# A change to a kernel

A Trainium2 kernel in Tile. Each change is traced through the code before it is run; then its result is given, and at the end why.

## The inputs

From the reference program:

~~~python
D_MODEL = 2048
BATCH = 1
SEQ = 256
DEPTH = 1
RMS_EPS = 1e-6
RWKV_WIDTH = D_MODEL // 2
RWKV_HEAD = 64
RWKV_HEADS = RWKV_WIDTH // RWKV_HEAD
DECAY_RANK = 64
AAA_RANK = 64
GATE_RANK = 160
RWKV_GN_EPS = 64e-5
S5_WIDTH = D_MODEL // 2
S5_GROUP = 16
S5_GROUPS = S5_WIDTH // S5_GROUP
S5_STATE = 64
DT_MIN = 1e-3
DT_MAX = 1e-1
N_GROUPS = 4
EXPERTS_PER_GROUP = 8
N_EXPERTS = N_GROUPS * EXPERTS_PER_GROUP
TOP_K_INNER = 2
D_EXPERT = D_MODEL // 4
RWKV_SPLITS = [RWKV_WIDTH, 2 * RWKV_WIDTH, 3 * RWKV_WIDTH, 3 * RWKV_WIDTH + DECAY_RANK, 3 * RWKV_WIDTH + DECAY_RANK + AAA_RANK]
RWKV_COLS = 3 * RWKV_WIDTH + DECAY_RANK + AAA_RANK + GATE_RANK
IN_SPLITS = [RWKV_COLS, RWKV_COLS + S5_WIDTH, RWKV_COLS + S5_WIDTH + D_MODEL]
IN_COLS = RWKV_COLS + S5_WIDTH + 2 * D_MODEL
kernel_name = "hybrid_rwkv7_s5_hmoe_block"
~~~

The reference program's inputs, by name, type and shape:

~~~text
x: float32 [1, 256, 2048]
norm_mix_g: float32 [1, 2048]
w_in: float32 [1, 2048, 8480]
rwkv_mu: float32 [1, 3360]
rwkv_w0: float32 [1, 1024]
rwkv_w_up: float32 [1, 64, 1024]
rwkv_a0: float32 [1, 1024]
rwkv_a_up: float32 [1, 64, 1024]
rwkv_g_up: float32 [1, 160, 1024]
rwkv_k_k: float32 [1, 1024]
rwkv_k_a: float32 [1, 1024]
rwkv_r_k: float32 [1, 16, 64]
rwkv_ln_w: float32 [1, 1024]
rwkv_ln_b: float32 [1, 1024]
rwkv_w_out: float32 [1, 1024, 2048]
s5_lam_re: float32 [1, 64, 64]
s5_lam_im: float32 [1, 64, 64]
s5_log_step: float32 [1, 64]
s5_b_re: float32 [1, 64, 64, 16]
s5_b_im: float32 [1, 64, 64, 16]
s5_c_re: float32 [1, 64, 16, 64]
s5_c_im: float32 [1, 64, 16, 64]
s5_d: float32 [1, 1024]
s5_w_glu_v: float32 [1, 1024, 2048]
s5_w_glu_g: float32 [1, 1024, 2048]
w_out: float32 [1, 2048, 2048]
norm_ffn_g: float32 [1, 2048]
router_group_w: float32 [1, 2048, 4]
router_group_b: float32 [1, 4]
router_expert_w: float32 [1, 2048, 32]
router_expert_b: float32 [1, 32]
moe_w_gate: float32 [1, 32, 2048, 512]
moe_w_up: float32 [1, 32, 2048, 512]
moe_w_down: float32 [1, 32, 512, 2048]
norm_final_g: float32 [2048]
~~~

## The kernel

This version passes the check below. Parts that the changes do not touch are left out, as marked.

~~~python
import math
from contextlib import ExitStack
import concourse.bass as bass
import concourse.tile as tile
from concourse import mybir
from concourse.masks import make_identity
from concourse._compat import with_exitstack
F32 = mybir.dt.float32
F32R = mybir.dt.float32r
I32 = mybir.dt.int32
AF = mybir.ActivationFunctionType
OP = mybir.AluOpType
AX = mybir.AxisListType
PSUM = bass.MemoryType.PSUM
DRAM = bass.MemoryType.DRAM
T = 256
D = 2048
W = 1024
NE = 32
CAP = 32
RMS_EPS = 1e-6
GN_EPS = 64e-5
C0 = math.exp(-0.5)
MAGIC = 12582912.0
TWO_PI = 2.0 * math.pi
PC = {}
# ... lines 27 to 31 left out
NPC = _o
class Timeline:
    LAT = 0.12
    def __init__(self):
        self.clk = dict.fromkeys(("pe", "dve", "act", "pool", "dma"), 0.0)
        self.wr, self.rd, self.base, self.ring = {}, {}, {}, {}
        self.table = self.rec = None
    def place(self, tag, bufs, t):
        r = self.ring.setdefault(tag, [])
        r.append(t.tensor.name)
        if len(r) > bufs:
            old = r.pop(0)
            self.base[r[-1]] = max([0.0] + [e for d in (self.wr, self.rd) for e, _ in d.get(old, {}).values()])
        return t
    def _cells(self, ap):
        row, n = ap.ap[0]
        row = row or 1 << 30
        p, c = divmod(ap.offset, row)
        ext = sum(st * (k - 1) for st, k in ap.ap[1:])
        nm = ap.tensor.name
        if nm not in self.wr:
            self.wr[nm], self.rd[nm] = {}, {}
        return nm, [(q, x) for q in range(p // 32, (p + n - 1) // 32 + 1) for x in range(c // 32, (c + ext) // 32 + 1)]
    def late(self, aps, d):
        for ap in aps:
            nm, cells = self._cells(ap)
            w = self.wr[nm]
            w.update((x, (w[x][0] + d, "dma")) for x in cells)
    def stamp(self, ap, t):
        nm, cells = self._cells(ap)
        self.wr[nm].update(dict.fromkeys(cells, (t, "dma")))
    def data(self, op):
        eng, t = op.eng, 0.0
        for a in op.ins:
            nm, cells = self._cells(a)
            w = self.wr[nm]
            for x in cells:
                if x in w:
                    t = max(t, w[x][0] + (op.own if w[x][1] == eng else self.LAT))
        for a in op.outs:
            nm, cells = self._cells(a)
            t = max(t, self.base.get(nm, 0.0) + self.LAT)
            for d in (self.wr[nm], self.rd[nm]):
                for x in cells:
                    if x in d and d[x][1] != eng:
                        t = max(t, d[x][0] + self.LAT)
        return t
    def emit(self, op):
        if op.eng is None:
            return op.f()
        c = op.cost
        if op.fn not in (None, AF.Copy, AF.Identity, AF.Square, AF.Abs, self.table):
            self.table = op.fn
            c += 1.28
# ... lines 86 to 96 left out
    def do(self, op):
        if self.rec is None:
            return self.emit(op)
        self.rec.append(op)
class Op:
    def __init__(self, eng, f, cost=0.0, outs=(), ins=(), own=0.0, fn=None, dma=False):
        self.eng, self.f, self.cost, self.outs, self.ins, self.own, self.fn, self.dma = eng, f, cost, outs, ins, own, fn, dma
class Paced:
    def __init__(self, eng, kind, tl):
        self._e, self._k, self._tl = eng, kind, tl
    def __getattr__(self, name):
        f = getattr(self._e, name)
        def g(*a, **k):
            aps = [x for x in a if hasattr(x, "tensor")]
            outs = [k[n] for n in ("out", "accum_out") if k.get(n) is not None]
            if "out" not in k:
                outs.append(aps.pop(0))
            ins = aps + [x for n, x in k.items() if n not in ("out", "accum_out") and hasattr(x, "tensor")]
            n = 1
            for d in outs[-1].shape[1:]:
                n *= d
            own, fn = 0.0, None
            if self._k == "pe":
                if name == "transpose":
                    c = 0.85e-3 * n
                else:
                    r, w = k["rhs"], k["lhsT"]
                    c = 0.42e-3 * n if r.dtype == F32R else 1.68e-3 * max(n, 64)
                    if w.shape[1] <= 64:
                        c *= 0.5 if w.shape[1] == 64 else 0.3
            elif self._k == "act":
                own = 0.1
                c = 0.085 + n * 0.84e-3 + 0.08 * sum(hasattr(k.get(x), "tensor") for x in ("scale", "bias"))
                fn = next((x for x in list(a) + list(k.values()) if isinstance(x, AF)), None)
            elif name == "dma_start":
                c = 1.0
            else:
                fast = name in ("tensor_scalar", "tensor_copy", "memset")
                c = 0.07 + n * (0.52e-3 if fast else 6.3e-3 if name == "reciprocal" else 1.04e-3)
                own = 0.1
            return self._tl.do(Op(self._k, lambda: f(*a, **k), c, outs, ins, own, fn, name == "dma_start"))
        return g
class Stream:
    def __init__(self, gen, tl, prio=0.0):
        self.gen, self.tl, self.prio, self.q, self.live, self.t = gen, tl, prio, [], True, None
    def head(self):
        while True:
            while self.q and self.q[0].eng is None:
                self.q.pop(0).f()
            if self.q or not self.live:
                return self.q[0] if self.q else None
            self.tl.rec, self.t = self.q, None
            try:
                d = next(self.gen)
            except StopIteration:
                d, self.live = None, False
            self.tl.rec = None
            if isinstance(d, str) and not self.q:
                return None
    def run(self):
        n = 1
        while self.q[0].eng == "pe" and n < len(self.q) and self.q[n].eng == "pe":
            n += 1
        return n
    def start(self):
        if self.t is None:
            self.t = max(self.tl.data(o) for o in self.q[:self.run()])
        return max(self.t, self.tl.clk[self.q[0].eng])
    def go(self):
        for _ in range(self.run()):
            self.tl.emit(self.q.pop(0))
        self.t = None
_BLOCKS = (["u%d" % j for j in range(8)] + ["lora", "xg"] + [c + str(j) for c in "rkv" for j in range(8)] +
           ["ga%d" % j for j in range(16)] + ["gb%d" % j for j in range(16)])
@with_exitstack
def hybrid_block(ctx: ExitStack, tc: tile.TileContext, x, win, win32, par, lora, gup, sb, sc, wglu, wro, wout,
                 rw, rb, mgu, md, fing, out):
    nc = tc.nc
    ctx.enter_context(tc.manual_schedule())
    cp = ctx.enter_context(tc.tile_pool(name="cp", bufs=1))
    ar = ctx.enter_context(tc.tile_pool(name="ar", bufs=1))
    psA = ctx.enter_context(ExitStack())
    pm = psA.enter_context(tc.tile_pool(name="pm", bufs=1, space=PSUM))
    sf = psA.enter_context(tc.tile_pool(name="sf", bufs=1))
    sw = psA.enter_context(tc.tile_pool(name="sw", bufs=1))
    pools = [sf]
    dr = ctx.enter_context(tc.tile_pool(name="dr", bufs=1, space=DRAM))
    cnt = [0]
    NA, NB, NW, NX = 18, 3, 2, 4
    live = [0]
    tl = Timeline()
    clk = tl.clk
    act, dve, pe, pool = (Paced(e, n, tl) for e, n in ((nc.scalar, "act"), (nc.vector, "dve"), (nc.tensor, "pe"),
                                                       (nc.gpsimd, "pool")))
    def slot(name, dtype=F32):
        cnt[0] += 1
        live[0] += 1
        assert live[0] <= NA, name
        return ar.tile([128, 2048], dtype, tag="a", bufs=NA, name=f"{name}_{cnt[0]}")
    def half(name, dtype=F32):
        cnt[0] += 1
        return ar.tile([128, 1024], dtype, tag="b", bufs=NB + 1, name=f"{name}_{cnt[0]}")
    def ctl(f):
        tl.do(Op(None, f))
    def free(n=1):
        def f():
            live[0] -= n
        ctl(f)
    def room(n):
        return live[0] + n <= NA
    def stile(shape, tag, bufs=2, dtype=F32):
        cnt[0] += 1
        return pools[0].tile(shape, dtype, tag=tag, bufs=bufs, name=f"{tag}_{cnt[0]}")
    halves = []
    rkv = lambda hf: ["%s%d" % (c, 4 * hf + j) for c in "rkv" for j in range(4)]
    blocks = lambda c, n: ["%s%d" % (c, j) for j in range(n)]
    r0, r1, gb_ = rkv(0), rkv(1), blocks("gb", 16)
    ORDER = (["u0","u1","lora"]+r0[:4]+["u2"]+r0[4:8]+["u3"]+r0[8:]+["u4","xg","w32","u5"]+gb_[:5]+["u6"]+gb_[5:8]+["u7"]+r1+gb_[8:]+blocks("ga",16) + blocks("glu", 16) + blocks("ro", 8))
    for n in ORDER:
        if n == "w32":
            halves.append((win32, 512))
            continue
        w = wglu[int(n[3:])] if n[:3] == "glu" else wro[int(n[2:])] if n[:2] == "ro" else win[_BLOCKS.index(n)]
        halves += [(w[:, 0:1024], 1024), (w[:, 1024:2048], 1024)]
    for n in range(4):
        for kh in range(8):
            halves.append((wout[kh * 256:(kh + 1) * 256, n * 512:(n + 1) * 512].rearrange("(k p) c -> p k c", p=128), 1024))
    etiles = []
    for e in range(NE + 1):
        if e < NE:
            etiles += [mgu[e, t] for t in range(8)]
        if e:
            etiles += [md[e - 1, k * 128:(k + 1) * 128, :] for k in range(4)]
    class Experts:
        def __init__(self):
            self.n = self.pos = self.spare = self.more = 0
            self.t, self.used = {}, []
        def issue(self, upto=10 ** 6, spare=0):
            while self.n < min(upto, len(etiles)) and (self.more or room(1 + spare)):
                x_ = self.more > 0
                if x_:
                    self.more -= 1
                    t = pools[0].tile([128, 2048], F32, tag="wx", bufs=NX, name=f"wx{self.n}")
                else:
                    t = slot("wt")
                nc.sync.dma_start(t, etiles[self.n])
                self.t[self.n] = (t, x_)
                self.n += 1
        def next(self):
            self.issue(self.pos + 1)
            self.pos += 1
            t, x_ = self.t.pop(self.pos - 1)
            self.used.append(x_)
            return t
        def done(self):
            self.more += sum(self.used)
            free(len(self.used) - sum(self.used))
            self.used = []
            self.issue(spare=self.spare)
    xw = Experts()
    class Halves:
        def __init__(self):
            self.pos = self.nd = self.nh = self.ok = self.used = 0
            self.raw, self.hi, self.lo, self.free = {}, {}, {}, []
        def load(self, upto):
            while self.nd < min(upto, len(halves)):
                src, w = halves[self.nd]
                t = half("wr")
                d = t[:, :w] if len(src.shape) == 2 else t.rearrange("p (k c) -> p k c", k=2)
                nc.sync.dma_start(d, src)
                self.raw[self.nd] = t
                clk["dma"] = max(clk["dma"], self.free[self.nd - NB] if self.nd >= NB else 6.0) + 1.5
                tl.stamp(t, clk["dma"] + 2.0)
                self.nd += 1
        def make(self, n, tag):
            w = halves[n][1]
            t = tl.place(tag, NW + 1, sw.tile([128, 1024], F32R, tag=tag, bufs=NW + 1, name=f"{tag}{n}"))
            if w < 1024:
                pool.memset(t[:, w:w + 128].bitcast(F32), 0.0)
            return t, w
        def split(self, n):
# ... lines 278 to 280 left out
            act.copy(t[:, :w], raw[:, :w])
            self.hi[n] = t
            t, w = self.make(n, "wl")
            dve.tensor_tensor(t[:, :w], raw[:, :w], self.hi[n].bitcast(F32)[:, :w], op=OP.subtract)
            self.lo[n] = t
            self.nh += 1
            def f():
                self.free.append(clk["dve"])
                self.ok += 1
            ctl(f)
        def splits(self):
            while self.nh < len(halves):
                while self.nh > self.used + NW:
                    yield "wait"
                self.split(self.nh)
                yield
        def upto(self, n):
            while self.nh < min(n, len(halves)):
                self.split(self.nh)
        def next(self):
            self.pos += 1
            return self.hi.pop(self.pos - 1), self.lo.pop(self.pos - 1)
        def done(self):
            def f():
                self.used += 1
            ctl(f)
    def split(hi, lo, src):
        act.copy(hi, src)
        dve.tensor_tensor(lo, src, hi.bitcast(F32), op=OP.subtract)
    hv = Halves()
    def mm3(ps, w, a, start, stop):
        for i, (x_, y_) in enumerate(((0, 0), (0, 1), (1, 0))):
            pe.matmul(ps, lhsT=w[x_], rhs=a[y_], start=start and i == 0, stop=stop and i == 2)
    xt = [slot("x") for _ in range(2)]
    for i in range(2):
        for h in range(2):
            nc.sync.dma_start(xt[i][:, h * 1024:(h + 1) * 1024], x[i * 128:(i + 1) * 128, h * 1024:(h + 1) * 1024])
    hv.load(NB - 1)
    prm = cp.tile([128, NPC], F32, name="prm")
    nc.gpsimd.dma_start(prm, par)
    def P(n, j=0, w=1):
        return prm[:, PC[n] + j:PC[n] + j + w]
    ident = cp.tile([128, 128], F32, name="ident")
    make_identity(nc, ident)
    jp = half("jp")[:, :128]
    pool.iota(jp, pattern=[[1, 128]], base=0, channel_multiplier=-1, allow_small_or_imprecise_dtypes=True)
    iot = cp.tile([128, T], F32, name="iot")
    pool.iota(iot, pattern=[[1, T]], base=0, channel_multiplier=0, allow_small_or_imprecise_dtypes=True)
    mask = cp.tile([128, 2, 128], F32, name="mask")
    dve.tensor_scalar(mask[:, 0], jp, 0.0, None, op0=OP.is_gt)
    dve.tensor_scalar(mask[:, 1], jp, 0.0, None, op0=OP.is_ge)
    bones = sf.tile([128, 128], F32, name="bones")
# ... lines 333 to 335 left out
    hsel = sf.tile([128, 4, 8], F32, name="hsel")
# ... lines 337 to 340 left out
    hsel_t = sf.tile([8, 4, 128], F32, name="hsel_t")
    cst = cp.tile([128, 8], F32, name="cst")
    for i, v in enumerate((RMS_EPS, GN_EPS, MAGIC, math.pi / 2, 1.0)):
        dve.memset(cst[:, i:i + 1], v)
    act.activation(cst[:, 5:6], cst[:, 0:1], AF.Sqrt)
    c_rms, c_gn, c_magic, c_hpi = (cst[:, i:i + 1] for i in range(4))
    def pmm():
        cnt[0] += 1
        return tl.place("mm", 2, pm.tile([128, 512], F32, tag="mm", bufs=2, name=f"mm_{cnt[0]}"))
    def ps5():
        cnt[0] += 1
        return tl.place("s5", 3, pm.tile([128, 512], F32, tag="s5", bufs=3, name=f"s5_{cnt[0]}"))
    def psd():
        cnt[0] += 1
        return tl.place("sd", 3, pm.tile([128, 512], F32, tag="sd", bufs=3, name=f"sd_{cnt[0]}"))
    hT = [[slot("hT", F32R) for _ in range(2)] for _ in range(2)]
    def hk(k):
        return [t[k // 8][:, (k % 8) * 256:(k % 8 + 1) * 256] for t in hT]
    ps = psd()
    for b in range(4):
        pe.transpose(ps[:8, b * 128:(b + 1) * 128], hsel[:, b], ident)
    dve.tensor_copy(hsel_t.rearrange("p a b -> p (a b)"), ps[:8])
    def rstd(ss, eps_ap, scale):
        r = stile([128, 1], "rs", 4)
        act.activation(r, ss, AF.Sqrt, bias=eps_ap, scale=scale)
        dve.reciprocal(r, r)
        return r
    dvd = sf.tile([128, 64], F32, name="dvd")
# ... lines 369 to 373 left out
    at = lambda k: banks[k // 4 * 2 + k % 2][:, k // 2 % 2 * T:(k // 2 % 2 + 1) * T]
    xs = [slot("sq") for _ in range(2)]
    for i in range(2):
        ss = stile([128, 4], "ss", 2)
        for h in range(2):
            act.activation(xs[i][:, h * 1024:(h + 1) * 1024], xt[i][:, h * 1024:(h + 1) * 1024], AF.Square,
                           accum_out=ss[:, h:h + 1])
            if h == 0:
                dve.tensor_scalar(ss[:, 2:3], ss[:, 0:1], 1.0 / D, RMS_EPS, op0=OP.mult, op1=OP.add)
        r = ss[:, 3:4]
        act.activation(r, ss[:, 1:2], AF.Sqrt, bias=ss[:, 2:3], scale=1.0 / D)
        dve.reciprocal(r, r)
        for g in range(4):
            cs = slice(g * 512, (g + 1) * 512)
            if i and g % 2:
                act.activation(xs[i][:, cs], xt[i][:, cs], AF.Copy, scale=r)
            else:
                dve.tensor_scalar(xs[i][:, cs], xt[i][:, cs], r, None, op0=OP.mult)
        for k in range(16):
            pe.transpose(at(k)[:, i * 128:(i + 1) * 128],
                         xs[i][:, k * 128:(k + 1) * 128], ident)
    for k in range(16):
        if k % 8 == 0:
            hv.upto(k // 8 + 1)
        ps = at(k)
        hi, lo = hk(k)
        act.activation(hi, ps, AF.Copy, scale=P("mixg", k))
        dve.scalar_tensor_tensor(lo, ps, P("mixg", k), hi.bitcast(F32), op0=OP.mult, op1=OP.subtract)
    del xt, xs
    free(4)
    done = set()
    evs, out_ = [], [0]
    def evac(f):
        out_[0] += 1
        ctl(lambda: evs.append(f))
    def evacs():
        def f():
            out_[0] -= 1
        while True:
            if evs:
                evs.pop(0)()
                ctl(f)
                yield
            else:
                yield "wait"
    def finish(*names):
        ctl(lambda: done.update(names))
    def block(acts, ps, ncol=128):
        n, h = len(acts), 8 if ncol == 128 else 16
        for k in range(n):
            if k % h == 0:
                while hv.ok <= hv.pos:
                    yield "wait"
                w = hv.next()
            o = k % h * ncol
            mm3(ps[:, :T], [t[:, o:o + 128] for t in w], acts[k], k == 0, k == n - 1)
# ... lines 430 to 434 left out
    def s5():
# ... lines 436 to 501 left out
        def load_b(kb):
            Bt[kb] = ring[:, 1536 + kb % 2 * 256:1792 + kb % 2 * 256].rearrange("p (a m) -> p a m", a=2)
            pool.dma_start(Bt[kb], sb[:, kb * 256:(kb + 1) * 256].rearrange("p (a m) -> p a m", a=2))
        load_b(0)
        def tables(q):
            E = ring[:, q % 3 * 512:q % 3 * 512 + 512].rearrange("p (a t) -> p a t", a=2)
            act.activation(E[:, 0], iot, AF.Copy, scale=c["fh"][:, q:q + 1])
            act.activation(E[:, 1], iot, AF.Identity, scale=c["f"][:, q:q + 1], bias=c_magic)
            dve.scalar_tensor_tensor(E[:, 0], E[:, 1], MAGIC, E[:, 0], op0=OP.subtract, op1=OP.subtract)
            dve.scalar_tensor_tensor(E[:, 0], iot, c["fl"][:, q:q + 1], E[:, 0], op0=OP.mult, op1=OP.subtract)
            act.activation(E[:, 1], E[:, 0], AF.Identity, bias=c_magic)
            dve.scalar_tensor_tensor(E[:, 0], E[:, 1], MAGIC, E[:, 0], op0=OP.subtract, op1=OP.subtract)
            act.activation(E[:, 1], E[:, 0], AF.Sin, scale=-TWO_PI)
            act.activation(E[:, 0], E[:, 0], AF.Abs)
            act.activation(E[:, 0], E[:, 0], AF.Sin, bias=c_hpi, scale=-TWO_PI)
            return E
        def u_of(kb):
            return St["u"][:, kb * T:(kb + 1) * T]
        def bu_of(q):
            kb, qi = divmod(q, 4)
            bu = ps5()
            if qi == 0 and kb < 7:
                load_b(kb + 1)
            for a in range(2):
                pe.matmul(bu[:, a * T:(a + 1) * T], lhsT=Bt[kb][32 * qi:32 * qi + 32, a],
                          rhs=u_of(kb)[32 * qi:32 * qi + 32], start=True, stop=True)
            return bu
        def out_of(q, pA, pB, yp):
            qi = q % 4
            for i, (cv, r) in enumerate(((CRv, pA[:, :T]), (CRv, pB[:, T:]), (CINv, pB[:, :T]), (CINv, pA[:, T:]))):
                pe.matmul(yp[32 * qi:32 * qi + 32, :T], lhsT=cv[:, q], rhs=r, start=(i == 0), stop=(i == 3))
        def skip_of(kb, yp):
            dve.scalar_tensor_tensor(u_of(kb), u_of(kb), P("sd", kb), yp[:, :T], op0=OP.mult, op1=OP.add)
        Es, bus, prods, yps = {}, {}, {}, {}
        at = dict.fromkeys(("tab", "bu", "mul", "prod", "out"), 0)
        def step(n):
            def f():
                at[n] += 1
            ctl(f)
        def tabs():
            for q in range(32):
                while q > at["prod"] + 2:
                    yield "wait"
                Es[q] = tables(q)
                step("tab")
                yield
# ... lines 548 to 600 left out
    def s5_part(n):
        while "s5" not in St:
            yield "wait"
        yield from St["s5"][n]
    def need(n=1):
        while not room(n):
            yield "wait"
    def rwkv(hf):
# ... lines 609 to 615 left out
        RK, VB = St["rk", hf], St["vb", hf]
# ... lines 617 to 623 left out
        KS = slot("KS")
# ... lines 625 to 639 left out
        SA = slot("SA")
# ... lines 641 to 655 left out
        PI = slot("PI")
        PP, IP = (PI[:, i * 1024:(i + 1) * 1024].rearrange("p (m t) -> p m t", m=8) for i in range(2))
# ... lines 658 to 669 left out
        act.activation(PP, IP, AF.Exp, scale=-C0)
        yield
        act.activation(IP, IP, AF.Exp, scale=C0)
        sfac = stile([128, 4], "sfac")
        act.activation(sfac, fac, AF.Exp, scale=-C0)
        act.activation(mid, mid, AF.Exp, scale=C0)
# ... lines 676 to 683 left out
        AR = slot("AR")
# ... lines 685 to 688 left out
        BK = slot("BK")
# ... lines 690 to 707 left out
        TM = slot("TM")
# ... lines 709 to 715 left out
        VT = [TM[:, 0:512], TM[:, 512:1024]]
        BT, KT = TM[:, 1024:1536], TM[:, 1536:2048]
# ... lines 718 to 731 left out
        def scores(dst, c, which, mk):
            pss = [psd(), psd()]
            for x, (b, ki, a) in enumerate(which):
                for hp in range(2):
                    pr = slice(64 * hp, 64 * hp + 64)
                    o = ki * 1024 + (2 * b + c) * 128
                    pe.matmul(pss[hp][:, x * 128:x * 128 + 128], lhsT=BK[pr, o:o + 128], rhs=ar4[pr, 2 * b + c, a],
                              start=True, stop=True)
            yield
            for hp in range(2):
                dve.tensor_mul(dst[hp].rearrange("p (x t) -> p x t", x=4), pss[hp].rearrange("p (x t) -> p x t", x=4),
                               mask[:, mk:mk + 1].to_broadcast([128, 4, 128]))
        def strict(dst, ki, c):
            yield from scores([dst[:, hp * 512:(hp + 1) * 512] for hp in range(2)], c, [(b, ki, 0) for b in B4], 0)
            yield
        def upto(dst, c):
            for bh in range(2):
                yield from scores([dst[:, (hp * 2 + bh) * 512:(hp * 2 + bh + 1) * 512] for hp in range(2)], c,
                       [(2 * bh + b2, ki, 1) for b2 in range(2) for ki in range(2)], 1)
                yield
        yield
        yield from need()
        AB = slot("AB")
        for c in range(2):
            yield from strict(AB[:, c * 1024:(c + 1) * 1024], 0, c)
        ad = dr.tile([16, 4, 32, 32], F32, tag="ad", bufs=2, name=f"ad{hf}")
        td = dr.tile([64, 1024], F32, tag="td", bufs=2, name=f"td{hf}")
# ... lines 759 to 765 left out
        A_, TT = ts_[:, :1024], ts_[:, 1024:1536]
# ... lines 767 to 788 left out
        TL = ug[:, 1536:].rearrange("p (m t) -> p m t", m=16)
# ... lines 790 to 792 left out
        YY = v_
        pool.memset(Sb, 0.0)
        yield
        for c in range(2):
            m_of = lambda h: (c * 2 + h % 2) * 4 + h // 2
            mat = lambda X, h: X[:, m_of(h) * 128:(m_of(h) + 1) * 128]
            KA = half("KA")
# ... lines 800 to 802 left out
            R = slot("R")
# ... lines 804 to 900 left out
    def heads():
        yield from rwkv(0)
        yield from rwkv(1)
    def shift(dst, ps, mcol, M=128):
        mu = P("mu", mcol)[:M]
        act.activation(dst, ps[:M, :T], AF.Copy, scale=om_mu[:M, mcol:mcol + 1])
        dve.scalar_tensor_tensor(dst[:, 1:], ps[:M, :T - 1], mu, dst[:, 1:], op0=OP.mult, op1=OP.add)
    sg = [[None, None], [None, None]]
    sgd = dr.tile([2, 128, 2048], F32, name="sgd")
    sgj = lambda i, j: sg[i][j // 8][:, (j % 8) * T:(j % 8 + 1) * T]
    def front():
        St["u"] = slot("u")
        St["lw"] = sf.tile([128, T], F32, name="lw")
        St["xg1"] = sf.tile([128, T], F32, name="xg1")
        St["xg2"] = sf.tile([32, T], F32, name="xg2")
        LORA = {"lora": ("lw", 24, AF.Tanh, 128, 64), "xg": ("xg1", 25, AF.Sigmoid, 128, 128),
# ... lines 917 to 939 left out
        def places(n):
            if n in ("r0", "r4"):
                return [("rk", int(n[1:]) // 4), ("vb", int(n[1:]) // 4)]
            return ["sg"] if n[0] == "g" and int(n[2:]) % 8 == 0 else []
# ... lines 944 to 959 left out
            def put(j, pv, pg):
                tg = stile([128, T], "tg")
                act.activation(tg, pg[:, :T], AF.Sigmoid)
                dve.tensor_mul(sgj(1, j), sgj(1, j), tg)
                dve.tensor_mul(sgj(1, j), sgj(1, j), pv[:, :T])
# ... lines 965 to 994 left out
        Y = (slot("Yh", F32R), slot("Yl", F32R))
# ... lines 996 to 1005 left out
        def put_mix(j, ps):
            tg = stile([128, T], "tg")
            dve.tensor_mul(tg, sgj(0, j), ps[:, :T])
            dve.tensor_add(tg, tg, sgj(1, j))
            split(*St["mix"](j), tg)
# ... lines 1011 to 1022 left out
    B_W, B_E, B_S, B_R, B_P, B_Q = 0.5, 0.4, 0.0, 0.5, 0.4, 0.2
# ... lines 1024 to 1029 left out
        for x_ in s5s:
            x_.prio = B_P if behind else B_S
        first = {}
        for x_ in streams:
# ... lines 1034 to 1050 left out
    def A(i, c, w=512):
        return acc[c // 1024][:, i, c % 1024:c % 1024 + w]
    xn = [[slot("xn", F32R) for _ in range(2)] for _ in range(2)]
    rt = slot("rt")
    rwt = rt[:, :576].rearrange("p (k e) -> p k e", k=16)
    nc.gpsimd.dma_start(rwt, rw)
    rbt = cp.tile([128, 36], F32, name="rbt")
    nc.gpsimd.dma_start(rbt, rb.to_broadcast([128, 36]))
    dve.tensor_mul(rwt, rwt, P("ffng", 0, 16)[:, :, None].to_broadcast([128, 16, 36]))
    ssp = cp.tile([128, 2, 4], F32, name="ssp")
    pl = psd()
    def after(n, pss):
        xT = [rt[:, 576 + 512 * i:1088 + 512 * i] for i in range(2)]
        pts = [None, None]
        for i in range(2):
            a = A(i, n * 512)
            dve.tensor_add(a, a, pss[i])
            act.activation(xT[i], a, AF.Square, accum_out=ssp[:, i, n:n + 1])
        yield
        if n < 3:
# ... lines 1071 to 1079 left out
        for i in range(2):
            for j in range(4):
                pe.matmul(pl[:, i * 36:(i + 1) * 36], lhsT=xT[i][:, j * 128:(j + 1) * 128], rhs=rwt[:, 4 * n + j],
                          start=(n == 0 and i == 0 and j == 0), stop=(n == 3 and j == 3), skip_group_check=True)
        yield
        for i in range(2):
            cs = slice(n * 512, (n + 1) * 512)
            split(xn[i][0][:, cs], xn[i][1][:, cs], A(i, n * 512))
    prev = iter(())
    for n in range(4):
        pss = [pmm(), pmm()] if n % 2 else [ps5(), ps5()]
        for kh in range(8):
            hv.upto(hv.pos + NW + 1)
            w = hv.next()
            next(prev, None)
            if kh % 3 == 2:
                xw.issue(xw.n + 1)
            for i in range(2):
                for kk in range(2):
                    k = 2 * kh + kk
                    a = [t[:, i * 128:(i + 1) * 128] for t in mix(k)]
                    wk = [t[:, kk * 512:(kk + 1) * 512] for t in w]
                    for x_, y_ in ((0, 0), (0, 1), (1, 0)):
                        pe.matmul(pss[i], lhsT=a[x_], rhs=wk[y_], start=(k == 0 and x_ + y_ == 0),
                                  stop=(k == 15 and x_ == 1))
        prev = after(n, pss)
    for _ in range(4):
        next(prev)
    free(4)
    rr = cp.tile([128, 2, 1], F32, name="rr")
    dve.tensor_reduce(rr, ssp, axis=AX.X, op=OP.add)
    act.activation(rr, rr, AF.Sqrt, bias=c_rms, scale=1.0 / D)
    dve.reciprocal(rr, rr)
    lg = cp.tile([128, 2, 36], F32, name="lg")
    for i in range(2):
        dve.scalar_tensor_tensor(lg[:, i], pl[:, i * 36:(i + 1) * 36], rr[:, i], rbt, op0=OP.mult, op1=OP.add)
    next(prev, None)
    free()
    psA.close()
# ... lines 1119 to 1121 left out
    pq = psB.enter_context(tc.tile_pool(name="pq", bufs=1, space=PSUM))
    pools[0] = psB.enter_context(tc.tile_pool(name="sB", bufs=1))
    def pst(tag, bufs, shape=(128, 512)):
        cnt[0] += 1
        return pq.tile(list(shape), F32, tag=tag, bufs=bufs, name=f"{tag}_{cnt[0]}")
    xw.more = NX
    xw.issue(spare=2)
    onesm = stile([128, 128], "onesm", 1, F32)
    pool.memset(onesm, 1.0)
    R = lambda n, w: stile([128, 2] + list(w), "ro_" + n, 1)
    bc = lambda ap, *w: ap.to_broadcast([128, 2] + list(w))
    def first_max(src, w, nm):
        m = R(nm + "m", [1])
        dve.tensor_reduce(m, src, axis=AX.X, op=OP.max)
        eq = R(nm + "e", [w])
        dve.tensor_tensor(eq, src, bc(m, w), op=OP.is_lt)
        dve.scalar_tensor_tensor(eq, eq, 100.0, bc(iot[:, None, 0:w], w), op0=OP.mult, op1=OP.add)
        ix = R(nm + "i", [1])
        dve.tensor_reduce(ix, eq, axis=AX.X, op=OP.min)
        oh = R(nm + "o", [w])
        dve.tensor_tensor(oh, bc(iot[:, None, 0:w], w), bc(ix, w), op=OP.is_equal)
        return m, oh
# ... lines 1144 to 1164 left out
    dve.tensor_mul(asg.rearrange("p i (g e) -> p i g e", g=4), bc(ohs[:, :, None, :], 4, 8), g48)
    pp = pst("tr", 2)
    pe.matmul(pp[:, 0:32], lhsT=mask[:, 0], rhs=asg[:, 0], start=True, stop=True)
    pe.matmul(pp[:, 32:64], lhsT=onesm, rhs=asg[:, 0], start=True, stop=False)
    pe.matmul(pp[:, 32:64], lhsT=mask[:, 0], rhs=asg[:, 1], start=False, stop=True)
    pos = R("pos", [32])
    dve.scalar_tensor_tensor(pos, pp[:, 0:64].rearrange("p (i e) -> p i e", i=2), 1.0, asg, op0=OP.add, op1=OP.mult)
    dve.tensor_scalar(pos, pos, 1.0, None, op0=OP.subtract)
    gts = R("gts", [32])
    gtr = R("gtr", [32, 2])
    ovd = dr.tile([128, 2, NE], F32, name="ovd")
    def weights():
# ... lines 1177 to 1199 left out
        return ov2
    G8, S4 = {}, {}
    identr = stile([128, 128], "identr", 1, F32R)
    act.copy(identr, ident)
    def gather(b):
        while not room(2):
            yield
        xw.spare = 0
        xg = [slot("xg") for _ in range(2)]
        oh = [stile([128, 8, CAP], "oh%d" % i, 1, F32R) for i in range(2)]
# ... lines 1210 to 1214 left out
        for d2 in range(8):
            ps = pst("tr", 2)
            for dd in range(2):
                d = 2 * d2 + dd
                for i in range(2):
                    for x_ in range(2):
                        pe.matmul(ps[:, dd * 256:(dd + 1) * 256], lhsT=xn[i][x_][:, d * 128:(d + 1) * 128],
                                  rhs=oh[i].rearrange("p a b -> p (a b)"), start=(i + x_ == 0), stop=(i + x_ == 2))
            for dd in range(2):
                d = 2 * d2 + dd
                act.activation(xg[d // 8][:, (d % 8) * 256:(d % 8 + 1) * 256], ps[:, dd * 256:(dd + 1) * 256],
                               AF.Copy, scale=P("ffng", d))
            yield
    def spread(q):
        oh = [stile([128, 4, 4, CAP], "ohr%d" % i, 1, F32R) for i in range(2)]
        for i in range(2):
            pb = pos[:, i, 4 * q:4 * q + 4][:, :, None, None].to_broadcast([128, 4, 4, CAP])
            dve.tensor_tensor(oh[i], iot[:, None, None, 0:CAP].to_broadcast([128, 4, 4, CAP]), pb, op=OP.is_equal)
        yield
        lt = lambda e, i: oh[i][:, e].rearrange("p a b -> p (a b)")
        gs = stile([128, 4, 2], "gs", 3)
        ot = half("ogT", F32R).rearrange("p (e t) -> p e t", e=4)
        S4[q] = gs, ot
        ps = pst("tr", 2)
        for e in range(4):
            for i in range(2):
                pe.matmul(ps[:, 2 * e:2 * e + 2], lhsT=lt(e, i).bitcast(F32), rhs=gtr[:, i, 4 * q + e],
                          start=(i == 0 and e == 0), stop=(i == 1), skip_group_check=True)
        dve.tensor_copy(gs.rearrange("p e x -> p (e x)"), ps[:, 0:8])
        yield
        for e in range(4):
            ps = pst("tr", 2)
            for i in range(2):
                pe.matmul(ps[:, i * 128:(i + 1) * 128], lhsT=lt(e, i), rhs=identr, start=True, stop=True)
            act.copy(ot[:, e], ps[:, :T])
            yield
    ssf = cp.tile([128, 2, 2], F32, name="ssf")
    fin = {}
    def finish(i, h):
        a = A(i, h * 1024, 1024)
        act.activation(fin["sq"], a, AF.Square, accum_out=ssf[:, i, h:h + 1])
        if h == 0:
            dve.tensor_mul(fin["o"][i][:, 0:1024], a, fin["g"][:, 0:1024])
    def store():
        r = stile([128, 2, 1], "rl")
        dve.tensor_reduce(r, ssf, axis=AX.X, op=OP.add)
        act.activation(r, r, AF.Sqrt, bias=c_rms, scale=1.0 / D)
        dve.reciprocal(r, r)
        for h in range(2):
            for i in range(2):
                o = fin["o"][i][:, h * 1024:(h + 1) * 1024]
                if h:
                    dve.scalar_tensor_tensor(o, A(i, 1024, 1024), r[:, i], fin["g"][:, 1024:2048], op0=OP.mult, op1=OP.mult)
                else:
                    act.activation(o, o, AF.Copy, scale=r[:, i])
                nc.sync.dma_start(out[i * 128:(i + 1) * 128, h * 1024:(h + 1) * 1024], o)
    def scatter(e, i, ys):
        ps = pst("sc", 1, (128, 2048))
        for x_ in range(2):
            for c in range(4):
                pr = slice(32 * c, 32 * c + 32)
                pe.matmul(ps[:, c * 512:(c + 1) * 512], lhsT=S4[e // 4][1][pr, e % 4, i * 128:(i + 1) * 128],
                          rhs=ys[pr, x_ * 512:(x_ + 1) * 512], start=(x_ == 0), stop=(x_ == 1))
        for h in range(2):
            a = A(i, h * 1024, 1024)
            dve.tensor_add(a, a, ps[:, h * 1024:(h + 1) * 1024])
        if i == 0:
            todo.append((scatter, e, 1, ys))
        if e == NE - 1:
            for h in range(2):
                finish(i, h)
    def down(e, hT_):
        g = S4[e // 4][0][:, e % 4, 0:1]
        yp = pst("y", 1)
        for k in range(4):
            wd = xw.next()
            lt = hT_[:, (k % 2) * 64 + (k // 2) * 32:(k % 2) * 64 + (k // 2) * 32 + 32]
            for c in range(4):
                pe.matmul(yp[32 * c:32 * c + 32, :], lhsT=lt, rhs=wd[:, c * 512:(c + 1) * 512],
                          start=(k == 0), stop=(k == 3), skip_group_check=True)
            xw.done()
            back()
        ys = half("ys", F32R)
        act.activation(ys[:, 0:512], yp, AF.Copy, scale=g)
        dve.scalar_tensor_tensor(ys[:, 512:1024], yp, g, ys.bitcast(F32)[:, 0:512], op0=OP.mult, op1=OP.subtract)
        todo.append((scatter, e, 0, ys))
    todo = []
    def back():
        fs, todo[:] = todo[::-1], []
        for f, *a in fs:
            f(*a)
    def beside(b):
        while at_e[0] % 8 < 1:
            yield
        yield from spread(2 * b + 1)
        while at_e[0] % 8 < 4:
            yield
        if b < 3:
            xw.spare = 2
            yield from gather(b + 1)
            yield from spread(2 * b + 2)
    gq = gather(0)
    next(gq)
    ov2 = weights()
    hd_, hT_ = None, None
    at_e = [0]
    for e in range(NE + 1):
        at_e[0] = e
        if e == 10:
            pov = pst("tr", 2)
            pe.matmul(pov[:, 0:1], lhsT=onesm, rhs=ov2, start=True, stop=True)
            ovn = stile([128, 1], "ovn", 1)
            dve.tensor_scalar(ovn, pov[:, 0:1], 0.0, float(NE), op0=OP.is_gt, op1=OP.mult)
            ovi = stile([128, 1], "ovi", 1, I32)
            dve.tensor_copy(ovi, ovn)
            nov = nc.values_load(ovi[0:1, 0:1], min_val=0, max_val=NE)
        if e == NE - 3:
            xw.spare = 1
        if e == NE - 2:
            xw.spare = 0
            fin["g"], f1 = slot("fg"), half("f1")
            for h in range(2):
                nc.gpsimd.dma_start(f1[32 * h:32 * h + 1], fing[:, h * 1024:(h + 1) * 1024])
        if e == NE - 1:
            for n in range(4):
                ps, h = pst("tr", 2), 32 * (n // 2)
                pe.matmul(ps, lhsT=onesm[h:h + 1], rhs=f1[h:h + 1, n % 2 * 512:(n % 2 + 1) * 512], start=True, stop=True)
                act.copy(fin["g"][:, n * 512:(n + 1) * 512], ps)
        if e < NE:
            xg = G8[e // 8]
            lh = lambda k: xg[k // 8][:, (k % 8) * 256 + (e % 8) * 32:(k % 8) * 256 + (e % 8) * 32 + 32]
            gu = pst("gu", 1)
            for kt in range(8):
                if e == 0:
                    next(gq)
                w = xw.next()
                for kk in range(2):
                    for c in range(4):
                        pe.matmul(gu[32 * c:32 * c + 32, 0:256], lhsT=lh(2 * kt + kk),
                                  rhs=w[:, kk * 1024 + c * 256:kk * 1024 + (c + 1) * 256],
                                  start=(kt + kk == 0), stop=(kt == 7 and kk == 1), skip_group_check=True)
                if kt % 2 and e:
                    next(gq, None)
                xw.done()
                back()
            if e == 0:
                for _ in gq:
                    pass
                for _ in spread(0):
                    pass
                gq = beside(0)
            if e % 8 == 7:
                for _ in gq:
                    pass
                gq = beside(e // 8 + 1) if e < NE - 1 else iter(())
                free(2)
            hd = stile([128, 256], "hd", 1)
            hi_ = slice(64, 128)
            r = S4[e // 4][0][:, e % 4, 1:2]
            act.activation(hd[hi_], gu[0:64, 0:256], AF.Silu, scale=r[0:64])
            dve.scalar_tensor_tensor(hd[hi_], gu[hi_, 0:256], r[hi_], hd[hi_], op0=OP.mult, op1=OP.mult)
        else:
            act.activation(ovn, c_rms, AF.Sqrt)
            fin["sq"], fin["o"] = half("sq"), [slot("o") for _ in range(2)]
        if e:
            down(e - 1, hT_)
        if e < NE:
            hps = pst("tr", 2)
            for j in range(2):
                pe.transpose(hps[:, j * 64:(j + 1) * 64], hd[hi_, j * 128:(j + 1) * 128], ident[hi_, 64:128])
            hT_ = stile([128, 128], "hT_", 1)
            act.copy(hT_, hps[:, 0:128])
    while todo:
        back()
    store()
    with tc.If(nov > 0):
        h2 = [slot("h2") for _ in range(2)]
        dg = half("dg")[:, :256].rearrange("p (i t) -> p i t", i=2)
        for i in range(2):
            dve.tensor_scalar(dg[:, i], ident, rr[:, i], None, op0=OP.mult)
        for d in range(16):
            ps = pst("tr", 2)
            for i in range(2):
                for x_ in range(2):
                    pe.matmul(ps[:, i * 128:(i + 1) * 128], lhsT=xn[i][x_].bitcast(F32)[:, d * 128:(d + 1) * 128],
                              rhs=dg[:, i], start=(x_ == 0), stop=(x_ == 1))
            act.activation(h2[d // 8][:, (d % 8) * 256:(d % 8 + 1) * 256], ps[:, :256], AF.Copy, scale=P("ffng", d))
        free(4)
    with tc.For_i(0, nov, 1) as ev:
        gt = stile([128, 2], "ogt", 1)
        nc.sync.dma_start(gt[:, :, None], ovd[:, :, bass.ds(ev, 1)])
        hid = slot("ohid")
        wts = [slot("owt") for _ in range(4)]
        for f in range(4):
            pgu = pst("gu", 1)
            for ti in range(2):
                wt = wts[(2 * f + ti) % 4]
                for t in range(8):
                    nc.sync.dma_start(wt[:, t * 256:(t + 1) * 256].rearrange("p (k c) -> p k c", k=2),
                                      mgu[bass.ds(ev, 1), t].rearrange("e p (k c) -> p (e k) c", k=2)
                                      [:, :, ti * 512 + f * 128:ti * 512 + (f + 1) * 128])
                for k in range(16):
                    pe.matmul(pgu[:, ti * 256:(ti + 1) * 256], lhsT=wt[:, k * 128:(k + 1) * 128],
                              rhs=h2[k // 8][:, (k % 8) * 256:(k % 8 + 1) * 256], start=(k == 0), stop=(k == 15))
            hf_ = hid[:, f * 256:(f + 1) * 256]
            act.activation(hf_, pgu[:, 0:256], AF.Silu)
            dve.tensor_mul(hf_, hf_, pgu[:, 256:512])
        wd = [slot("owd") for _ in range(4)]
        for f in range(4):
            nc.sync.dma_start(wd[f], md[bass.ds(ev, 1)].rearrange("e (f p) c -> p (e f) c", p=128)[:, f, :])
        for i in range(2):
            for n in range(4):
                ps = pst("tr", 2)
                for f in range(4):
                    pe.matmul(ps, lhsT=hid[:, f * 256 + i * 128:f * 256 + i * 128 + 128],
                              rhs=wd[f][:, n * 512:(n + 1) * 512], start=(f == 0), stop=(f == 3))
                a = A(i, n * 512)
                dve.scalar_tensor_tensor(a, ps, gt[:, i:i + 1], a, op0=OP.mult, op1=OP.add)
        free(9)
    with tc.If(nov > 0):
        for i in range(2):
            for h in range(2):
                finish(i, h)
        store()
def _lay_out(inputs):
    import numpy as np
    f = {k: np.asarray(v) for k, v in inputs.items()}
    win = f["w_in"][0].reshape(16, 128, 8480)
    r0, k0, v0, lo, xg, u0, ga, gb = 0, 1024, 2048, 3072, 3200, 3360, 4384, 6432
    starts = [u0 + 128 * j for j in range(8)] + [lo, xg]
    for base, n in ((r0, 8), (k0, 8), (v0, 8), (ga, 16), (gb, 16)):
        starts += [base + 128 * j for j in range(n)]
    W1 = np.empty((66, 128, 16, 128), np.float32)
    for i, s in enumerate(starts):
        W1[i] = win[:, :, s:s + 128].transpose(1, 0, 2)
    w32 = win[:, :, 3328:3360].transpose(1, 0, 2).reshape(128, 512)
    col = lambda a: a.reshape(-1, 128).T
    mu = f["rwkv_mu"][0]
    mucols = np.zeros((128, 27), np.float32)
    mucols[:, :26] = mu[:3328].reshape(26, 128).T
    mucols[:32, 26] = mu[3328:]
    stc = lambda a: a.reshape(32, 128).T
    lst = np.repeat(f["s5_log_step"][0][:, None], 64, axis=1)
    par = np.concatenate([col(f["norm_mix_g"][0]), col(f["norm_ffn_g"][0]), mucols,
                          col(f["rwkv_w0"][0]), col(f["rwkv_a0"][0]), col(f["rwkv_k_k"][0]),
                          col(f["rwkv_k_a"][0]), col(f["rwkv_r_k"][0].reshape(-1)), col(f["rwkv_ln_w"][0]),
                          col(f["rwkv_ln_b"][0]), col(f["s5_d"][0]), stc(f["s5_lam_re"][0]),
                          stc(f["s5_lam_im"][0]), stc(lst)], axis=1)
    lora = np.concatenate([f["rwkv_w_up"][0], f["rwkv_a_up"][0]], axis=0)
    sb = np.zeros((4, 2, 16, 8, 2, 2, 64), np.float32)
    scm = np.zeros((2, 64, 2, 32, 2, 16), np.float32)
    for a, (bn, cn) in enumerate((("s5_b_re", "s5_c_re"), ("s5_b_im", "s5_c_im"))):
        b_ = f[bn][0].reshape(8, 4, 2, 64, 16)
        c_ = f[cn][0].reshape(32, 2, 16, 64)
        for gl in range(2):
            sb[:, gl, :, :, a, gl, :] = b_[:, :, gl].transpose(1, 3, 0, 2)
            scm[gl, :, a, :, gl, :] = c_[:, gl].transpose(2, 0, 1)
    gl_ = np.stack([f["s5_w_glu_v"][0], f["s5_w_glu_g"][0]])
    wglu = gl_.reshape(2, 8, 128, 16, 128).transpose(3, 2, 0, 1, 4).reshape(16, 128, 2048)
    wro = f["rwkv_w_out"][0].reshape(8, 128, 8, 2, 128).transpose(2, 1, 3, 0, 4).reshape(8, 128, 2048)
    rwm = np.concatenate([f["router_group_w"][0], f["router_expert_w"][0]], axis=1)
    rbm = np.concatenate([f["router_group_b"][0], f["router_expert_b"][0]])[None]
    mgu = np.stack([f["moe_w_gate"][0], f["moe_w_up"][0]], axis=2)
    mgu = mgu.reshape(32, 8, 2, 128, 2, 512).transpose(0, 1, 3, 2, 4, 5)
    return dict(x=f["x"][0], win=W1.reshape(66, 128, 2048), win32=w32, par=par, lora=lora, gup=f["rwkv_g_up"][0],
                sb=sb.reshape(128, 2048), sc=scm.reshape(128, 2048), wglu=wglu, wro=wro, wout=f["w_out"][0],
                rw=rwm.reshape(16, 128, 36).transpose(1, 0, 2), rb=rbm, mgu=mgu.reshape(32, 8, 128, 2048), md=f["moe_w_down"][0], fing=f["norm_final_g"][None])
_OUTS = [((T, D), "float32")]
def kernel(**inputs):
    import numpy as _np
    import concourse.bacc as _bacc
    import concourse.tile as _tile
    from concourse import mybir as _mybir
    from concourse.bass_utils import run_bass_kernel_spmd as _run
    nc = _bacc.Bacc("TRN2", target_bir_lowering=False, num_devices=1)
    arrays, args = {}, {}
    for name, a in _lay_out(inputs).items():
        a = _np.ascontiguousarray(a)
        arrays[f"in_{name}_dram"] = a
        args[name] = nc.dram_tensor(f"in_{name}_dram", a.shape, _mybir.dt.from_np(a.dtype), kind="ExternalInput").ap()
    shape, dtype = _OUTS[0]
    args["out"] = nc.dram_tensor("out_0_dram", shape, _mybir.dt.from_np(_np.dtype(dtype)), kind="ExternalOutput").ap()
    with _tile.TileContext(nc) as tc:
        hybrid_block(tc, **args)
    r = _run(nc, [arrays], core_ids=[0])
    return r.results[0]["out_0_dram"].reshape(1, T, D)
~~~

## The check

Each version is built for the chip and then run in the instruction-level simulator with its race detector on. The run must end, and the outputs must be finite and agree with the reference within bounds. A version can fail by a data race, a semaphore race, a deadlock, NaN or inf, wrong values, a read of memory that it has not written, or a refusal by the build. The simulator fills memory that was never written with NaN and refuses most reads of bytes that still belong to an earlier tile. Tile gives a tile its slot at its first write; tiles of one tag take their slots in the order in which the code first writes them, while other ready work may be reordered; a deadlock over slots is found when the kernel is built.

## Change 1, to the kernel above

~~~diff
--- before.py
+++ after.py
@@ -170,7 +170,7 @@
            ["ga%d" % j for j in range(16)] + ["gb%d" % j for j in range(16)])
 @with_exitstack
 def hybrid_block(ctx: ExitStack, tc: tile.TileContext, x, win, win32, par, lora, gup, sb, sc, wglu, wro, wout,
-                 rw, rb, mgu, md, fing, out):
+                 rw, rb, mgu, md, mdl, fing, out):
     nc = tc.nc
     ctx.enter_context(tc.manual_schedule())
     cp = ctx.enter_context(tc.tile_pool(name="cp", bufs=1))
@@ -226,7 +226,7 @@
         if e < NE:
             etiles += [mgu[e, t] for t in range(8)]
         if e:
-            etiles += [md[e - 1, k * 128:(k + 1) * 128, :] for k in range(4)]
+            etiles += [md[e - 1, k * 128:(k + 1) * 128, :] if e < NE else mdl[k] for k in range(4)]
     class Experts:
         def __init__(self):
             self.n = self.pos = self.spare = self.more = 0
@@ -1248,13 +1248,13 @@
                 pe.matmul(ps[:, i * 128:(i + 1) * 128], lhsT=lt(e, i), rhs=identr, start=True, stop=True)
             act.copy(ot[:, e], ps[:, :T])
             yield
-    ssf = cp.tile([128, 2, 2], F32, name="ssf")
+    ssf = cp.tile([128, 2, 4], F32, name="ssf")
     fin = {}
-    def finish(i, h):
-        a = A(i, h * 1024, 1024)
-        act.activation(fin["sq"], a, AF.Square, accum_out=ssf[:, i, h:h + 1])
-        if h == 0:
-            dve.tensor_mul(fin["o"][i][:, 0:1024], a, fin["g"][:, 0:1024])
+    def finish(i, c):
+        a = A(i, c * 512)
+        act.activation(fin["sq"][:, :512], a, AF.Square, accum_out=ssf[:, i, c:c + 1])
+        if c < 3:
+            dve.tensor_mul(fin["o"][i][:, c * 512:(c + 1) * 512], a, fin["g"][:, c * 512:(c + 1) * 512])
     def store():
         r = stile([128, 2, 1], "rl")
         dve.tensor_reduce(r, ssf, axis=AX.X, op=OP.add)
@@ -1262,12 +1262,14 @@
         dve.reciprocal(r, r)
         for h in range(2):
             for i in range(2):
-                o = fin["o"][i][:, h * 1024:(h + 1) * 1024]
+                o = [fin["o"][i][:, c * 512:(c + 1) * 512] for c in (2 * h, 2 * h + 1)]
+                act.activation(o[0], o[0], AF.Copy, scale=r[:, i])
                 if h:
-                    dve.scalar_tensor_tensor(o, A(i, 1024, 1024), r[:, i], fin["g"][:, 1024:2048], op0=OP.mult, op1=OP.mult)
+                    dve.scalar_tensor_tensor(o[1], A(i, 1536), r[:, i], fin["g"][:, 1536:], op0=OP.mult, op1=OP.mult)
                 else:
-                    act.activation(o, o, AF.Copy, scale=r[:, i])
-                nc.sync.dma_start(out[i * 128:(i + 1) * 128, h * 1024:(h + 1) * 1024], o)
+                    dve.tensor_scalar(o[1], o[1], r[:, i], None, op0=OP.mult)
+                nc.sync.dma_start(out[i * 128:(i + 1) * 128, h * 1024:(h + 1) * 1024],
+                                  fin["o"][i][:, h * 1024:(h + 1) * 1024])
     def scatter(e, i, ys):
         ps = pst("sc", 1, (128, 2048))
         for x_ in range(2):
@@ -1280,9 +1282,6 @@
             dve.tensor_add(a, a, ps[:, h * 1024:(h + 1) * 1024])
         if i == 0:
             todo.append((scatter, e, 1, ys))
-        if e == NE - 1:
-            for h in range(2):
-                finish(i, h)
     def down(e, hT_):
         g = S4[e // 4][0][:, e % 4, 0:1]
         yp = pst("y", 1)
@@ -1298,6 +1297,36 @@
         act.activation(ys[:, 0:512], yp, AF.Copy, scale=g)
         dve.scalar_tensor_tensor(ys[:, 512:1024], yp, g, ys.bitcast(F32)[:, 0:512], op0=OP.mult, op1=OP.subtract)
         todo.append((scatter, e, 0, ys))
+    def down_last(hT_):
+        while todo:
+            back()
+        e = NE - 1
+        g = S4[e // 4][0][:, e % 4, 0:1]
+        ys = half("ys", F32R)
+        for c in range(4):
+            wd, yp = xw.next(), pst("tr", 2)
+            for k in range(4):
+                lt = hT_[:, (k % 2) * 64 + (k // 2) * 32:(k % 2) * 64 + (k // 2) * 32 + 32]
+                for x_ in range(4):
+                    pe.matmul(yp[32 * x_:32 * x_ + 32, 0:128], lhsT=lt,
+                              rhs=wd[:, k * 512 + x_ * 128:k * 512 + (x_ + 1) * 128],
+                              start=(k == 0), stop=(k == 3), skip_group_check=True)
+            xw.done()
+            hi, lo = (ys[:, x_ * 512 + c * 128:x_ * 512 + (c + 1) * 128] for x_ in range(2))
+            act.activation(hi, yp[:, 0:128], AF.Copy, scale=g)
+            dve.scalar_tensor_tensor(lo, yp[:, 0:128], g, hi.bitcast(F32), op0=OP.mult, op1=OP.subtract)
+            ps = pst("sc", 1, (128, 2048)).rearrange("p (x c) -> p x c", x=4)
+            for i in range(2):
+                for n, v in enumerate((hi, lo)):
+                    for x_ in range(4):
+                        pr = slice(32 * x_, 32 * x_ + 32)
+                        pe.matmul(ps[:, x_, i * 128:(i + 1) * 128], lhsT=S4[e // 4][1][pr, e % 4, i * 128:(i + 1) * 128],
+                                  rhs=v[pr], start=(n == 0), stop=(n == 1), skip_group_check=True)
+                a = A(i, c * 512)
+                a = a.rearrange("p (x c) -> p x c", x=4)
+                dve.tensor_add(a, a, ps[:, :, i * 128:(i + 1) * 128])
+            for i in range(2):
+                finish(i, c)
     todo = []
     def back():
         fs, todo[:] = todo[::-1], []
@@ -1376,7 +1405,9 @@
         else:
             act.activation(ovn, c_rms, AF.Sqrt)
             fin["sq"], fin["o"] = half("sq"), [slot("o") for _ in range(2)]
-        if e:
+        if e == NE:
+            down_last(hT_)
+        elif e:
             down(e - 1, hT_)
         if e < NE:
             hps = pst("tr", 2)
@@ -1384,8 +1415,6 @@
                 pe.transpose(hps[:, j * 64:(j + 1) * 64], hd[hi_, j * 128:(j + 1) * 128], ident[hi_, 64:128])
             hT_ = stile([128, 128], "hT_", 1)
             act.copy(hT_, hps[:, 0:128])
-    while todo:
-        back()
     store()
     with tc.If(nov > 0):
         h2 = [slot("h2") for _ in range(2)]
@@ -1433,8 +1462,8 @@
         free(9)
     with tc.If(nov > 0):
         for i in range(2):
-            for h in range(2):
-                finish(i, h)
+            for c in range(4):
+                finish(i, c)
         store()
 def _lay_out(inputs):
     import numpy as np
@@ -1478,7 +1507,8 @@
     mgu = mgu.reshape(32, 8, 2, 128, 2, 512).transpose(0, 1, 3, 2, 4, 5)
     return dict(x=f["x"][0], win=W1.reshape(66, 128, 2048), win32=w32, par=par, lora=lora, gup=f["rwkv_g_up"][0],
                 sb=sb.reshape(128, 2048), sc=scm.reshape(128, 2048), wglu=wglu, wro=wro, wout=f["w_out"][0],
-                rw=rwm.reshape(16, 128, 36).transpose(1, 0, 2), rb=rbm, mgu=mgu.reshape(32, 8, 128, 2048), md=f["moe_w_down"][0], fing=f["norm_final_g"][None])
+                rw=rwm.reshape(16, 128, 36).transpose(1, 0, 2), rb=rbm, mgu=mgu.reshape(32, 8, 128, 2048), md=f["moe_w_down"][0],
+                mdl=f["moe_w_down"][0, 31].reshape(4, 128, 4, 512).transpose(2, 1, 0, 3).reshape(4, 128, 2048), fing=f["norm_final_g"][None])
 _OUTS = [((T, D), "float32")]
 def kernel(**inputs):
     import numpy as _np
~~~

### Trace

1. Hunks in order.
- Signature and `_lay_out`: new DRAM input `mdl`, shape [4, 128, 2048], a re-layout of expert 31's down weights.
- `etiles`: the last four weight tiles become `mdl[k]`.
- `ssf` grows to [128, 2, 4]. `finish(i, c)` works on 512 columns and writes `fin["o"]` for c < 3.
- `store`: scales per 512 columns, split between ScalarE and VectorE, with the same four DMAs.
- `scatter`: the `finish` calls are removed.
- New `down_last`: PSUM tags "tr" (2 bufs) and "sc" (1 buf, 4 banks), tag "b" for `ys`, four `xw.next()`.
- Main loop: `down_last` runs at `e == NE`, and the trailing `while todo` is removed.
- Overflow branch: `finish` runs for c in 0..3.

2. Does `mdl` hold what the matmuls index? `moe_w_down[0, 31]` is [512, 2048]. `reshape(4, 128, 4, 512)` gives axes (k, p, c, col), and `transpose(2, 1, 0, 3)` gives (c, p, k, col). So `mdl[c][p, k*512 + col]` = W[k*128 + p, c*512 + col]. The operand `wd[:, k * 512 + x_ * 128:...]` is contraction block k, output columns c*512 + x_*128 onward. For c=3, k=3, x_=3 the slice is 1920:2048, inside the tile. In `etiles`, `e < NE` fails only at e = 32, where `down_last` takes four tiles in order c = 0..3. The tile count is unchanged, and the overflow loop still reads `md`.

3. Accumulation in `yp`. `lt` is the same expression as in `down`, [128, 32]. Each `yp[32 * x_:32 * x_ + 32, 0:128]` is one quadrant of one bank. The Trainium skill, "PSUM — Partial Sum Buffer", states that a first matmul clears the written-bits of the whole bank only on the quadrants it writes, and that groups in different quadrants are independent. At k=0 each x_ clears its own quadrant, and k=1..3 add. All four use 128 contraction rows, so they are column tiles, which may share a bank. Partition 32*x_ + s then holds capacity slot s, columns c*512 + x_*128 + 0..127.

4. `hi` and `lo`. `hi` = `ys[:, c*128:...]` and `lo` = `ys[:, 512 + c*128:...]`. For c=0 these are 0:128 and 512:640, for c=3 they are 384:512 and 896:1024. Both are written before the matmuls read them. `g` is per partition, and `spread` builds it from a one-hot repeated four times over CAP, so each quadrant carries the same gates. ScalarE reads `yp`, then VectorE reads `yp`. VectorE also takes `hi` as input, so it waits for the ScalarE instruction. It has one PSUM tensor input, which is legal.

5. The scatter matmuls, bank by bank. `ps` is viewed as [128, 4, 512], so x_ selects bank x_. Row tile x_ (partitions `pr`) writes only bank x_, so no two row tiles share a bank. The output is 128 columns, `lhsT` is [32, 128] and `v[pr]` is [32, 128], both F32R and starting at the same partition.
 - i=0: n=0 starts in each bank at columns 0:128, and n=1 accumulates.
 - i=1: n=0 has `start=True` at columns 128:256 of the same banks.
 Can the i=1 start break the i=0 group? It clears bits, not data. The same page states that matmuls start and complete in program order, so both i=0 matmuls have finished by then. The i=0 sums stay readable and nothing accumulates on them again. After the clear, i=1's n=0 sets its own bits and n=1 adds.

6. Is there a bank conflict between `dve.tensor_add(a, a, ps[:, :, 0:128])` and the i=1 matmuls? Both touch all four banks in different columns, which would collide if unordered. They are accesses by two engines within one tile, and Tile serialises same-bank pairs of different engines within a tensor. The read is traced first, so the i=1 writes wait for it. The next c takes a new "sc" tile whose slot is released after both adds.

7. The add itself. `A(i, c * 512)` is `acc[c*512 // 1024][:, i, ...]`, 512 wide, rearranged to [128, 4, 128]. Element (x, j) is column c*512 + x*128 + j, which matches bank x, column i*128 + j. Only columns 0:256 of each bank are read, all written in step 5.

8. Pending scatters. At the end of trip e=31, `down(30)` leaves `(scatter, 30, 0, ys)` in `todo`. Trip e=32 has no gate/up loop. `while todo: back()` runs scatter(30, 0), which queues scatter(30, 1), and the second pass runs that. `down_last` adds nothing to `todo`, so the removed trailing loop has no work left. Every earlier expert is in `acc` before `finish`.

9. Slots of tag "b" (4 bufs). Order near the end: `ys` of expert 29, `ys` of expert 30, "sq", `ys` of `down_last`, then "dg". `f1` came at e=30 and is last read at e=31. `fin["sq"]` is created before the new `ys` but first written after it. Four slots cover ys30, the new `ys`, "sq" and one more. ys29 and `f1` have no readers left, so neither write waits on a later instruction. "dg" needs one slot while only "sq" stays live. The sequence of `half` calls is the same as before, with `down_last`'s `ys` in place of `down(31)`'s.

10. Slots of tag "a". `fin["o"]` is now first written at c=0, while `mdl` tiles 1..3 are still to be read. Could the "o" write wait on a slot that a later matmul holds? `live` counts both "o" slots at the `slot("o")` calls, under `assert live[0] <= NA`, before `down_last` begins, and those calls are unchanged. At e=32 the `xg` slots are freed, at most four weight tiles remain, and `issue` has nothing left once `self.n` reaches the end. Live tiles stay within 18, so a free slot exists at the first write. Each `xw.done()` follows the 16 matmuls that read `wd`. No PSUM tag is added: "tr" 2, "sc" 4, "gu" 1 and "y" 1 make 8 banks. `hps` is read by `act.copy(hT_, ...)` before the "tr" ring comes round to it.

11. `finish` and `store`. `ssf[:, i, c]` is written for all eight pairs before `tensor_reduce` sums four partial sums of squares. For h=0, `o[0]` (0:512) is scaled by ScalarE and `o[1]` (512:1024) by VectorE. For h=1, `o[0]` (1024:1536) was written by `finish` at c=2, and `o[1]` (1536:2048) is computed fresh from `r`, `A(i, 1536)` and `fin["g"][:, 1536:]`, the last two [128, 512]. Each column gets the gain once and `r` once. `fin["g"]` is filled at e=31. The overflow branch rewrites `ssf` and columns 0:1536 before its own `store`. Whether `accum_out` overwrites is not changed by the diff, since each column of `ssf` is written once per pass.

12. Weighing. `Timeline.emit` is partly left out, and no argument above rests on it. Layout, accumulation flags, slots and output coverage all trace correctly. The riskiest new access is the i=1 `start` matmul into banks that hold the i=0 result. It is closed by `stop=(n == 1)` ending the i=0 group earlier in TensorE program order, and by `dve.tensor_add` being traced on the same tile before it. The version is expected to pass.

Verdict before the run: it passes the check (chance of passing: 82 in 100).

### Result

The version passed the check. It also gave the right result on a Trainium2 chip.

## Why change 1 passed

A near version failed with a data race:

~~~text
PsumBankConflict: PSUM bank conflict (core 0): PE WRITE(y_1318_14021) and the earlier PE WRITE(y_1318_14021) both use PSUM bank 3, partitions 0-31, and nothing orders them: the earlier instruction is PE instruction #9161 and engine PE is only synchronized with PE instructions through #9160. PSUM collision: two Tensor Engine matmuls from different row tiles (stationary operands at SBUF partitions 0 and 32, tiling mode 32x128) write the same PSUM bank quadrant (partitions 0-127 and 0-127) without ordering. The PE array runs different row tiles of one tiling mode concurrently; on trn2 this is NRT error 1004 (PSUM_COLLISION) at 4 or more fp32 columns per matmul and silently wrong sums at 1-2 col [cut]
~~~

From that version to this one:

~~~diff
--- before.py
+++ after.py
@@ -1316,13 +1316,14 @@
             act.activation(hi, yp[:, 0:128], AF.Copy, scale=g)
             dve.scalar_tensor_tensor(lo, yp[:, 0:128], g, hi.bitcast(F32), op0=OP.mult, op1=OP.subtract)
+            ps = pst("sc", 1, (128, 2048)).rearrange("p (x c) -> p x c", x=4)
             for i in range(2):
-                ps = pst("gu" if i else "y", 1)
                 for n, v in enumerate((hi, lo)):
                     for x_ in range(4):
                         pr = slice(32 * x_, 32 * x_ + 32)
-                        pe.matmul(ps[:, x_ * 128:(x_ + 1) * 128], lhsT=S4[e // 4][1][pr, e % 4, i * 128:(i + 1) * 128],
-                                  rhs=v[pr], start=(n + x_ == 0), stop=(n == 1 and x_ == 3), skip_group_check=True)
+                        pe.matmul(ps[:, x_, i * 128:(i + 1) * 128], lhsT=S4[e // 4][1][pr, e % 4, i * 128:(i + 1) * 128],
+                                  rhs=v[pr], start=(n == 0), stop=(n == 1), skip_group_check=True)
                 a = A(i, c * 512)
-                dve.tensor_add(a, a, ps)
+                a = a.rearrange("p (x c) -> p x c", x=4)
+                dve.tensor_add(a, a, ps[:, :, i * 128:(i + 1) * 128])
             for i in range(2):
                 finish(i, c)
~~~

The most fragile place is the scatter matmuls in `down_last`. Their operands `S4[e // 4][1][pr, ...]` and `v[pr]` have 32 rows and start at partitions 0, 32, 64 and 96, so the four values of `x_` are four row tiles. The deciding rule is in the Trainium skill, "PSUM — Partial Sum Buffer": different row tiles may not access one bank at the same time, and software must keep them apart. The message states the same for trn2.

The near version took `ps = pst("gu" if i else "y", 1)`, one bank, and wrote `ps[:, x_ * 128:(x_ + 1) * 128]`. All four row tiles then wrote one bank on partitions 0-127. The message names tile `y_1318_14021` and stationary operands at partitions 0 and 32, which fits `x_` = 0 and `x_` = 1 at i=0.

This version takes `pst("sc", 1, (128, 2048))` viewed as `p x c` with x=4. Each `x_` spans 512 fp32, one 2 KiB bank, so `ps[:, x_, i * 128:(i + 1) * 128]` gives each row tile its own bank. `scatter` is protected the same way by `ps[:, c * 512:(c + 1) * 512]`. `start=(n == 0)` clears the written-bits of each bank, and group i=0 ends before i=1 starts.

The trace in hindsight. Step 5 decided it: "Row tile x_ (partitions `pr`) writes only bank x_". Step 12 is wrong that no argument rests on `Timeline.emit`: its printed lines call `op.f()` only for control operations, so the instruction order that steps 5 and 6 use depends on the lines left out. Step 12 also credits `stop=(n == 1)`, but the PSUM page named above states that the last-matmul flag has no observable effect on hardware; program order and the traced `dve.tensor_add` do that work. Step 12 ranked the i=1 `start` matmul as the riskiest access; the near version's run shows that the row-tile bank assignment is where a fault arose. Step 7 rested on the shape of `acc`, whose allocation is left out. Step 9 left out a live tile of tag "b": the `ogT` tile `S4[e // 4][1]`, which `down_last` reads through its last matmuls, so the "one more" slot in that count is taken, not spare. Step 10 asserted that live tiles stay within 18 without a full count. Step 11 took the overwrite behaviour of `accum_out` as unchanged. The pass settles these for the tested path; whether the overflow branch under `tc.If(nov > 0)` executed is not shown.

To carry over. When a change adds matmuls whose operands have 32 rows and start at partitions 0, 32, 64 and 96, work out the PSUM bank of each output and check that no two row tiles write the same bank and quadrant without ordering. Disjoint columns of one bank do not separate them.
